# A change to a kernel

A Trainium2 kernel in raw Bass. Each change is traced through the code before it is run; then its result is given, and at the end why.

## The inputs

From the reference program:

~~~python
D_MODEL = 1024
BATCH = 1
SEQ = 1024
DEPTH = 1
DEC_BATCH = 1
DEC_SEQ = 64
PAST_LEN = 256
CHUNK = 64
MIX_WIDTH = D_MODEL
RWKV_WIDTH = MIX_WIDTH // 2
RWKV_HEAD = 64
RWKV_HEADS = RWKV_WIDTH // RWKV_HEAD
DECAY_LORA = 32
AAA_LORA = 32
GATE_LORA = 64
GLA_WIDTH = MIX_WIDTH - RWKV_WIDTH
GLA_HEADS = 4
GLA_DV = GLA_WIDTH // GLA_HEADS
GLA_DK = GLA_DV // 2
GLA_KEY_WIDTH = GLA_HEADS * GLA_DK
GLA_GATE_RANK = 16
GLA_TAU = 16.0
RWKV_PROJ = 3 * RWKV_WIDTH + DECAY_LORA + AAA_LORA + GATE_LORA
GLA_PROJ = 2 * GLA_KEY_WIDTH + GLA_WIDTH + GLA_GATE_RANK + GLA_WIDTH
IN_PROJ = RWKV_PROJ + GLA_PROJ
N_GROUPS = 4
EXPERTS_PER_GROUP = 4
N_EXPERTS = N_GROUPS * EXPERTS_PER_GROUP
TOP_K = 2
D_EXPERT = 512
RMS_EPS = 1e-6
LNX_EPS = 64e-5
kernel_name = "rwkv7_gla_hier_moe_streaming_step"
~~~

The reference program's inputs, by name, type and shape:

~~~text
x_prompt: float32 [1, 1024, 1024]
x_sample: float32 [1, 64, 1024]
c_prompt: float32 [1, 1024]
c_sample: float32 [1, 1024]
state_rwkv_shift: float32 [1, 1, 1664]
state_rwkv_wkv: float32 [1, 1, 8, 64, 64]
state_gla_kv: float32 [1, 1, 4, 64, 128]
w_ada: float32 [1, 1024, 6144]
b_ada: float32 [1, 6144]
norm1_g: float32 [1, 1024]
norm2_g: float32 [1, 1024]
w_in: float32 [1, 1024, 3216]
mu_shift: float32 [1, 1664]
w0: float32 [1, 512]
w_decay_up: float32 [1, 32, 512]
a0: float32 [1, 512]
w_a_up: float32 [1, 32, 512]
w_g_up: float32 [1, 64, 512]
k_k: float32 [1, 512]
k_a: float32 [1, 512]
r_k: float32 [1, 8, 64]
lnx_w: float32 [1, 512]
lnx_b: float32 [1, 512]
w_gla_gate_up: float32 [1, 16, 256]
b_gla_gate: float32 [1, 256]
gla_norm_g: float32 [1, 512]
w_out: float32 [1, 1024, 1024]
w_router_group: float32 [1, 1024, 4]
b_router_group: float32 [1, 4]
w_router_expert: float32 [1, 1024, 16]
b_router_expert: float32 [1, 16]
w_expert_gate: float32 [1, 16, 1024, 512]
w_expert_up: float32 [1, 16, 1024, 512]
w_expert_down: float32 [1, 16, 512, 1024]
w_ada_final: float32 [1024, 2048]
b_ada_final: float32 [2048]
normf_g: float32 [1024]
~~~

## The kernel

This version passes the check below. Parts that the changes do not touch are left out, as marked.

~~~python
from contextlib import ExitStack
import concourse.bass as bass
from concourse import mybir
F32 = mybir.dt.float32
I32 = mybir.dt.int32
U32 = mybir.dt.uint32
ALU = mybir.AluOpType
ACT = mybir.ActivationFunctionType
AX_X = mybir.AxisListType.X
P = 128
D = 1024
KT = D // P
SEQ = 1024
DEC = 64
T = SEQ + DEC
NP = SEQ // P
NT = NP + 1
# ... lines 18 to 37 left out
TAIL_AT = tail_places()
T_TAIL = NE
# ... lines 40 to 60 left out
def build(nc, a, o, debug=None):
    ctx = ExitStack()
    with ctx:
        def sem(name):
            return nc.alloc_semaphore(name=name)
# ... lines 66 to 69 left out
        d = {
            "scores": dram("block_scores", (2, 16, 4 * DIAG)),
            "inverse": dram("block_inverse", (2, 64, 256)),
            "mod": dram("mod_rows", (2, 8 * D)),
            "feat": dram("feature_major", (F_TILES * P, T)),
            "x1": dram("x_after_mixer", (T, D)),
            "h2": dram("moe_input", (T, D)),
            "y": dram("expert_rows", (NTILE * P, D)),
        }
        banks = ctx.enter_context(nc.psum_tensor("banks", [P, 8 * 512], F32))
        psum = [banks[:, 512 * i:512 * i + 512] for i in range(8)]
        c = {
            "ident": sb("ident", [P, P]), "ones": sb("ones", [P, P]), "headones": sb("headones", [P, P]),
            "after": sb("after", [P, P]),
# ... lines 84 to 96 left out
            "slots": sb("slots", [P, NT, 2], I32),
            "block_expert": sb("block_expert", [1, NBO + 1], I32),
            "share": sb("share", [P, NT, 2]),
            "shifts": sb("shifts", [P, 13, 2]),
            "by_place": sb("by_place", [P, 2, NE]),
            "strict16": sb("strict16", [P, 16, 16]),
# ... lines 103 to 108 stand in the diff
                c["xT"] = xT
                modulation_block(nc, a, d, c, psum)
                projection_block(nc, a, d, c, banks)
            recurrence_block(nc, a, o, d, c, psum)
        with nc.sbuf_tensor("final_rows", [P, 2, 3, D], F32) as final_rows:
            experts_block(nc, a, d, c, psum, final_rows)
# ... lines 115 to 123 left out
def substitution(pool, U, N, V, part, strict, ident, m, then, last):
    G_ = pool
    then(G_.tensor_tensor(N[0:m], U[0:m], strict[0:m], ALU.mult))
    then(G_.tensor_tensor(V[0:m], N[0:m], ident[0:m], ALU.add))
    for r in range(14, 0, -1):
        shape = [m, r, 15 - r]
        to = part[0:m, 0:r * (15 - r)].rearrange("p (s t) -> p s t", s=r)
        rows = V[0:m, 0:r, r + 1:16]
        then(G_.tensor_tensor(to, N[0:m, 0:r, r:r + 1].to_broadcast(shape), V[0:m, r:r + 1, r + 1:16].to_broadcast(shape), ALU.mult))
        add = G_.tensor_tensor(rows, rows, to, ALU.add)
# ... lines 134 to 136 left out
def keep_running(pe, bank, ident, count):
    for _ in range(count):
        pe.matmul(bank[:, 0:P], ident[:, :], ident[:, :], start=True, stop=True)
def over4(mask):
    return mask.unsqueeze(1).to_broadcast([mask.shape[0], 4, mask.shape[1]])
def need(eng, sem, value):
    if not isinstance(value, int) or value > 0:
        eng.wait_ge(sem, value)
def reg(eng, value):
    return value if isinstance(value, int) else eng.to_reg(value)
def modulation_block(nc, a, d, c, psum):
    with nc.cleanup_on_exit(), ExitStack() as ctx:
        def sem(name):
            return nc.alloc_semaphore(name=name)
# ... lines 151 to 155 left out
        cs = sb("cs", [2, D])
        ce = sb("ce", [2, D])
        cT = c["cT"]
        prow = sb("prow", [P, P])
        xin = sb("xin", [P, NT, D])
        sq = sb("sq", [P, D])
# ... lines 162 to 170 left out
        w_loaded = [[sem(f"w_loaded{g}{i}") for i in range(2)] for g in range(2)]
        x_loaded = [sem(f"x_loaded{n}") for n in range(NT)]
        c_loaded = sem("c_loaded")
        first_loaded = sem("first_loaded")
        b_loaded = sem("b_loaded")
        brow_zeroed = sem("brow_zeroed")
        p_loaded = sem("p_loaded")
        consts_made = sem("consts_made")
        by_place_made = sem("by_place_made")
        ident_made = sem("ident_made")
        mask_step = sem("mask_step")
        c_step = sem("c_step")
        c_turned = sem("c_turned")
        cT_ready = sem("cT_ready")
        p_turned = sem("p_turned")
        p_read = sem("p_read")
        mod_done = sem("mod_done")
        row_ready = sem("row_ready")
        row_turned = sem("row_turned")
        modT_read = sem("modT_read")
        squared = sem("squared")
        rstd_ready = sem("rstd_ready")
        log_ready = sem("log_ready")
        xn_ready = sem("xn_ready")
        x_turned = [sem(f"x_turned{i}") for i in range(2)]
        x_read = [sem(f"x_read{i}") for i in range(2)]
        scale_ready = sem("scale_ready")
        eps_made = sem("norm_eps_made")
# ... lines 199 to 206 left out
        cT_zeroed = sem("cT_zeroed")
        block = ctx.enter_context(nc.Block())
        @block.sync
        def _(sp):
# ... lines 211 to 216 left out
            for g in range(2):
                for half in range(2):
                    sp.dma_start(W[:, g, 4 * half:4 * half + 4, :], wa[:, 4 * half:4 * half + 4, 1024 * g:1024 * g + 1024]).then_inc(w_loaded[g][half], 16)
# ... lines 220 to 222 left out
        def _(pool):
# ... lines 224 to 234 left out
            nc.gpsimd.affine_select(out=c["ident"][:, :], in_=c["ones"][:, :], pattern=[[1, P]], compare_op=ALU.is_equal,
# ... lines 236 to 251 left out
            for p_ in range(NE):
                for i, v in enumerate((S_MAIN + TAILS[p_], T_TAIL * P - S_MAIN + TAIL_AT[p_])):
# ... lines 254 to 259 left out
        def _(pe):
            pe.wait_ge(ident_made, 1)
            pe.wait_ge(c_step, 4)
            for k in range(KT):
                mm = pe.transpose(psum[6][:, 2 * k:2 * k + 2], cs[:, k * P:(k + 1) * P], c["ident"][0:2, 0:2])
            mm.then_inc(c_turned, 1)
            pe.wait_ge(cT_ready, 1)
            def x_tile(n):
                m = rows_of(n)
                pe.wait_ge(xn_ready, n + 1)
                for h in range(2):
                    need(pe, x_read[h], n - 1)
                    for q in range(4):
                        mm = pe.transpose(x_b[n % 2][h][:, q * P:q * P + m], xin[0:m, n, (4 * h + q) * P:(4 * h + q + 1) * P],
                                          c["ident"][0:m, 0:m])
                    mm.then_inc(x_turned[h], 1)
            def mod_group(g):
                for q in range(KT):
                    if q % 4 == 0:
                        if g or q:
                            keep_running(pe, psum[2], c["ident"], 8)
# ... lines 281 to 285 left out
            def turn_row(g):
                pe.wait_ge(row_ready, g + 1)
                for h in range(2):
                    mm = pe.transpose(row_b[g][:, P * h:P * h + P], modrow[:, g, P * h:P * h + P], c["ident"][:, :])
# ... lines 290 to 293 left out
            pe.transpose(psum[7][:, 0:NPAR], prow[0:NPAR, :], c["ident"][0:NPAR, 0:NPAR]).then_inc(p_turned, 1)
# ... lines 295 to 301 left out
        def _(act):
# ... lines 303 to 310 left out
            def rstd_of(n):
# ... lines 312 to 316 left out
                nc.scalar.activation(rstd[0:m, n:n + 1], ss[0:m, n:n + 1], ACT.Ln, scale=1.0 / D, bias=eps[0:m, :]).then_inc(log_ready, 1)
# ... lines 318 to 335 left out
        def _(dve):
# ... lines 337 to 363 left out
            for half in range(2):
                q = slice(64 * half, 64 * half + 64)
                nc.vector.tensor_copy(c["ident64"][q, :], c["ident"][q, q]).then_inc(mask_step, 1)
# ... lines 367 to 369 left out
            for half in range(2):
                q = slice(64 * half, 64 * half + 64)
# ... lines 372 to 384 left out
def projection_block(nc, a, d, c, banks):
    with nc.cleanup_on_exit(), ExitStack() as ctx:
        sems = {}
        def sg(name):
            if name not in sems:
                sems[name] = nc.alloc_semaphore(name=name)
            return sems[name]
# ... lines 392 to 396 left out
        up = sb("up", [P, P])
# ... lines 398 to 420 left out
        X1 = slice(0, SEQ)
        X2 = slice(SEQ, T)
        H_SPANS = ((0, slice(0, 352)), (0, slice(352, SEQ)), (1, X2))
# ... lines 424 to 428 left out
        feat = d["feat"]
# ... lines 430 to 442 left out
        def mod_piece(j, u):
            if u < 2:
                at = 2 * D + D * j + 512 * u
                return w_ada, a["b_ada"], at, at
            return w_fin, b_fin, 512 * LAST_FINAL, 6 * D + 512 * LAST_FINAL
        def of_bank(first, i, rows=P):
            three = banks[0:rows, 512 * first:512 * first + 1536].rearrange("p (c t) -> p c t", c=3)
            return three[:, 0:2, 0:352] if i == 0 else three[:, 2, 0:T - 704]
        def of_row(buf, i, rows=slice(0, P), at=0):
            if i == 0:
                return buf[rows, at:at + 704].rearrange("p (c t) -> p c t", c=2)
            return buf[rows, at + 704:at + T]
# ... lines 455 to 459 left out
        def _(sp):
# ... lines 461 to 503 left out
                if j < NJ - 1:
                    up_load(j + 1)
                else:
                    mod_load(j, 2)
            for name in ("va0", "vb0", "ga0", "gb0", "va1", "q1", "k1", "ga1", "gb1", "vb1"):
# ... lines 509 to 515 stand in the diff
            sp.wait_ge(sg("ada_done"), PIECES)
            for n in "ABKRWG":
                sp.wait_ge(sg("stored_" + n), 16 * NJ)
            sp.wait_ge(sg("stored_V"), 16 * NJ)
            fetch(0, F_QD)
            store("K", F_KI + 1, NJ + 2)
            store("W", F_SG + 2, NJ + 2)
            for n in "AR":
                sp.wait_ge(sg("stored_" + n), 16 * (NJ + 2))
            for n in "BK":
                sp.wait_ge(sg("stored_" + n), 16 * (NJ + 1))
            sp.wait_ge(sg("last_K_stored"), 16)
            fetch(F_QD, F_EARLY)
            store("G", F_SG + 3, NJ + 2)
# ... lines 530 to 537 stand in the diff
            nc.gpsimd.memset(gate_up[:, :, :], 0.0).then_inc(sg("gate_up_zeroed"), 1)
            nc.gpsimd.memset(reset[:, :], 1.0).then_inc(sg("reset_filled"), 1)
            for n in "rkv":
                nc.gpsimd.memset(raw[n][:, 0:1], 0.0).then_inc(sg("reset_filled"), 1)
            pool.wait_ge(sg("reset_filled"), 4)
            nc.gpsimd.memset(tiles(reset)[:, :, 0:1], 0.0).then_inc(sg("reset_made"), 1)
# ... lines 544 to 562 left out
            def store(n, row, src, ready):
                need(pool, sg("made_" + n), ready)
                pool.dma_start(feat[bass.ds(row * P, P), :], src[:, :]).then_inc(sg("stored_" + n), 16)
# ... lines 566 to 570 left out
            def features(j):
# ... lines 572 to 577 left out
                pool.dma_start(feat[bass.ds((F_V + j) * P, P), :], mix["v"][:, :]).then_inc(sg("stored_V"), 16)
# ... lines 579 to 606 left out
        def out_of(first, i, rows=P):
            lo, hi = CHUNKS[i]
            return banks[0:rows, 512 * (first + i):512 * (first + i) + hi - lo]
        @block.tensor
        def _(pe):
            def project(dst, w):
                for i, (lo, hi) in enumerate(CHUNKS):
# ... lines 614 to 616 left out
            def raise_rank(dst, lo_row, hi_row, src):
                for i, (lo, hi) in enumerate(CHUNKS):
                    mm = pe.matmul(out_of(dst, i), up[lo_row:hi_row, :], src[lo_row:hi_row, lo:hi], start=True, stop=True)
                return mm
            def head_sums(dst, src):
                for i, (lo, hi) in enumerate(CHUNKS):
# ... lines 623 to 635 left out
            def raise_two(src):
                for i, (lo, hi) in enumerate(CHUNKS):
# ... lines 638 to 642 left out
            for i, (lo, hi) in enumerate(CHUNKS):
# ... lines 644 to 647 left out
            def diagonal(j, g):
# ... lines 649 to 652 left out
                q = slice(64 * g, 64 * g + 64)
                for u in range(2):
                    for v in range(1 + u):
                        at = slice(64 * v, 64 * v + 64) if u else slice(SEQ, T)
# ... lines 657 to 698 left out
            def gate_rank(p):
                pe.wait_ge(sg("dg_made"), 1)
                pe.wait_ge(sg("gate_up_loaded"), 128)
                for i, (lo, hi) in enumerate(CHUNKS):
# ... lines 703 to 707 left out
            for i, (lo, hi) in enumerate(CHUNKS):
# ... lines 709 to 733 left out
            keep_running(pe, mod_bank, c["ident"], 17)
        @block.scalar
        def _(act):
# ... lines 737 to 746 left out
            def take(n, src, done, index):
                need(act, sg(n + "_mixed"), done * 2)
# ... lines 749 to 852 left out
        def _(dve):
# ... lines 854 to 860 left out
            def token_mix(n, dst, mu, done, index, step):
# ... lines 862 to 867 left out
                nc.vector.scalar_tensor_tensor(dst[:, X1], df[:, X1], mu, r[:, 1:SEQ + 1], ALU.mult, ALU.add).then_inc(sg(done), 1)
                nc.vector.scalar_tensor_tensor(dst[:, X2], df[:, X2], mu, r[:, SEQ + 2:], ALU.mult, ALU.add).then_inc(sg(done), 1)
# ... lines 870 to 889 left out
            token_mix("v", kk, par[:, PC["mu"] + 12:PC["mu"] + 13], "lora_mixed", slice(12, 13), 0)
# ... lines 891 to 994 left out
def recurrence_block(nc, a, o, d, c, psum):
    with nc.cleanup_on_exit(), ExitStack() as ctx:
        sems = {}
        def sg(name):
            if name not in sems:
                sems[name] = nc.alloc_semaphore(name=name)
            return sems[name]
        def sb(name, shape, dt=F32):
            return ctx.enter_context(nc.sbuf_tensor("mixer_" + name, shape, dt))
        ident, ones, headones = c["ident"], c["ones"], c["headones"]
# ... lines 1005 to 1019 left out
        S, Ss = sb("S", [P, NJ, 64]), sb("Ss", [P, NJ, P])
# ... lines 1021 to 1023 left out
        w_out = sb("w_out", [P, KT, D])
# ... lines 1025 to 1028 left out
        rows = sb("rows", [P, 3, D])
        rows_s = sb("rows_s", [P, 3, 512])
        HALF = ((slice(0, DEC), slice(0, 512)), (slice(DEC, P), slice(512, D)))
        x, x1, h2 = [sb(n, [P, D]) for n in ("x", "x1", "h2")]
# ... lines 1033 to 1040 left out
        st = sb("st", [P, 4])
        x_all = [a["x_prompt"].rearrange("a t d -> (a t) d"), a["x_sample"].rearrange("a t d -> (a t) d")]
        feat = d["feat"].rearrange("(f p) t -> p f t", p=P)
        GATE, SCALE, SHIFT = 0, 1, 2
        block = ctx.enter_context(nc.Block())
        def w(eng, name, value):
            need(eng, sg(name), value)
# ... lines 1048 to 1059 left out
        def head(h):
            return h // 2, slice(64 * (h % 2), 64 * (h % 2) + 64)
        def halves(m):
            return [slice(0, 64), slice(64, P)][:m // 64]
        def lanes(n0):
            return slice(0, DEC if n0 == 1 else P)
# ... lines 1066 to 1077 left out
        def _(sp):
            def store(n):
                w(sp, "x1_made", 2 * (n + 1))
                sp.dma_start(d["x1"][(n - 1) * P:n * P, :], x1[:, :]).then_inc(sg("x1_stored"), 16)
                w(sp, "h2_made", n + 1)
                sp.dma_start(d["h2"][(n - 1) * P:n * P, :], h2[:, :]).then_inc(sg("h2_stored"), 16)
            def store_sample():
                w(sp, "x1_made", 2)
                for (q, cols), name in zip(HALF, ("x1_stored", "x1_half_stored")):
                    sp.dma_start(d["x1"][T - DEC:T, cols], x1[q, 0:512]).then_inc(sg(name), 16)
                w(sp, "h2_made", 1)
                for (q, cols), name in zip(HALF, ("h2_stored", "h2_half_stored")):
                    sp.dma_start(d["h2"][T - DEC:T, cols], h2[q, 0:512]).then_inc(sg(name), 16)
            def load_feats(n):
                u, cols = n % 2, slice((n - 1) * P, n * P)
                w(sp, "O_done", n - 1)
                w(sp, "Y_done", n - 1)
                for lo, hi in ((0, 20), (28, 36)):
                    sp.dma_start(feats[u][:, lo:hi, :], feat[:, lo:hi, cols]).then_inc(sg(f"feats{u}_loaded"), 16)
            def load_gates(n):
                u, cols = n % 2, slice((n - 1) * P, n * P)
                w(sp, "yg_made", n - 1)
                w(sp, "yr_made", n - 1)
                for lo, hi in ((20, 28), (36, 40)):
                    sp.dma_start(feats[u][:, lo:hi, :], feat[:, lo:hi, cols]).then_inc(sg(f"gates{u}_loaded"), 16)
# ... lines 1103 to 1118 left out
            def load_sample():
                for (q, cols), name in zip(HALF, ("x_loaded", "x_half_loaded")):
                    sp.dma_start(x[q, 0:512], x_all[1][:, cols]).then_inc(sg(name), 16)
            def second_feats(lo, hi, name):
                sp.dma_start(feats[1][:, lo:hi, :], feat[:, lo:hi, 0:P]).then_inc(sg(name), 16)
# ... lines 1124 to 1126 left out
            def row(i, at):
                sp.dma_start(rows[:, i, :], d["mod"][0:1, at * D:(at + 1) * D].to_broadcast([P, D])).then_inc(sg("rows_loaded"), 16)
                for q, cols in HALF:
                    sp.dma_start(rows_s[q, i, :], d["mod"][1:2, at * D + cols.start:at * D + cols.stop].to_broadcast([DEC, 512])).then_inc(sg("rows_loaded"), 16)
# ... lines 1131 to 1143 left out
            def third_loads():
                part_of_w_out(2)
                part_of_w_out(3)
                sp.dma_start(h2[:, :], a["norm2_g"].to_broadcast([P, D])).then_inc(sg("rows_loaded"), 16)
                for q, cols in HALF:
                    sp.dma_start(x1[q, 0:512], a["norm2_g"][:, cols].to_broadcast([DEC, 512])).then_inc(sg("rows_loaded"), 16)
                row(SCALE, 4)
                row(GATE, 2)
                row(SHIFT, 3)
# ... lines 1153 to 1157 left out
            def states_out(i, count):
                wkv_out, gla_out = ((o[3], o[4]), (o[6], o[7]))[i]
                w(sp, "wkv_turned", count)
                sp.dma_start(wkv_out.rearrange("l b h v k -> v (l b h) k"), wkv[0:64, i, :].rearrange("v (h k) -> v h k", h=8)).then_inc(sg("states_out"), 16)
                w(sp, "G_kept", count)
                g_out = gla_out.rearrange("l b (p q) k v -> q k (l b p) v", q=2)
                for q in range(2):
                    sp.dma_start(g_out[q], gkeep[64 * q:64 * q + 64, i, :, :]).then_inc(sg("states_out"), 16)
            load_blocks(0, DEC)
            sp.dma_start(feats[0][:, F_EARLY:F_TILES, 0:DEC], feat[:, F_EARLY:F_TILES, SEQ:T]).then_inc(sg("feats0_loaded"), 16)
            state_loads()
            first_loads()
            load_blocks(1, P)
            load_sample()
            second_loads()
            third_loads()
            for n in range(2, NT):
                load_feats(n)
# ... lines 1176 to 1190 left out
            for name in ("x1", "h2"):
                sp.wait_ge(sg(name + "_stored"), 16 * NT + 1)
                sp.wait_ge(sg(name + "_half_stored"), 16)
        @block.tensor
        def _(pe):
            def turn(bank, src, m, n1, name):
                for j in range(src.shape[1]):
                    mm = pe.transpose(bank[0:m, j * P:(j + 1) * P], src[:, j, 0:m], ident[:, :])
# ... lines 1199 to 1206 left out
            FIRST, SECOND = slice(0, 64), slice(64, P)
# ... lines 1208 to 1212 left out
            def by_halves(bank, lhs, rhs, m, done, by=1):
# ... lines 1214 to 1216 left out
                mm.then_inc(done, by)
            def back(n0, n):
                tail = n0 == NT
# ... lines 1220 to 1222 left out
                def gvar():
                    w(pe, "O_squared", n0)
                    if tail:
# ... lines 1226 to 1228 left out
                    pe.matmul(by_four(psum[0 if tail else 7], n0), ones[:, :], ors[:, :, lanes(n0)], start=True, stop=True).then_inc(sg("gvar_done"), 1)
                def var():
                    w(pe, "yc_squared", n0)
                    if not tail:
                        w(pe, "TGV_read", n + 1)
                    pe.matmul(by_four(psum[7], n0), headones[:, :], yrs[:, :, lanes(n0)], start=True, stop=True).then_inc(sg("var_done"), 1)
                def wo(part, half, begins, ends):
                    def run():
                        if begins and tail:
                            w(pe, f"gated{half}", n0 - 1)
                            w(pe, "S_made", n0)
                        elif begins:
                            w(pe, f"TI{1 - half}_made", 2 * n + 2)
# ... lines 1242 to 1244 left out
                        for q in range(4 * part, 4 * part + 4):
                            mm = pe.matmul(psum[4 - 2 * half][:, :], yT[:, q, :], w_out[:, q, 512 * half:512 * half + 512],
                                           start=begins and q == 4 * part, stop=ends and q == 4 * part + 3)
                        if ends:
                            mm.then_inc(sg(f"wo{half}_done"), 1)
                    return run
                def ht(half):
                    def run():
                        if tail:
                            w(pe, ("gr_made", "XX1_made")[half], (n0, 3 * NT)[half])
                        elif half == 0:
# ... lines 1256 to 1262 stand in the diff
                        mm.then_inc(sg(f"ht{half}_done"), 1)
                    return run
                def rt():
                    w(pe, "ht0_read", n0)
                    w(pe, "ht1_read", n0)
# ... lines 1268 to 1272 left out
                def rt_fold():
# ... lines 1274 to 1277 left out
                def wo_sample(part):
                    def run():
# ... lines 1280 to 1283 left out
                        for q in range(4 * part, 4 * part + 4):
                            for half, cols in HALF:
                                mm = pe.matmul(psum[4][half, :], yT[:, q, 0:DEC], w_out[:, q, cols], start=q == 0, stop=q == KT - 1)
                                if q == KT - 1:
                                    mm.then_inc(sg(f"wo{half.start // DEC}_done"), 1)
                    return run
                def sum_sample():
                    w(pe, "x1_squared", n0)
                    for half, cols in HALF:
                        mm = pe.matmul(psum[4][half, 0:1], c["ident64"][:, :], st[:, 0:1], start=True, stop=True)
                    mm.then_inc(sg("x1_summed"), 1)
                def ht_sample():
                    w(pe, "ATT1_read", n + 1)
                    w(pe, "h2_made", n0)
                    for q in range(4):
                        mm = pe.transpose(psum[7][:, q * P:q * P + P], h2[:, q * P:q * P + P], ident[:, :])
                        if q >= 2:
                            mm.then_inc(sg(f"ht{q - 2}_done"), 1)
                if n0 == 1:
                    return {"mu": mu, "gvar": gvar, "var": var, "wo0a": wo_sample(0), "wo1a": wo_sample(1), "sum_sample": sum_sample, "ht0": ht_sample, "rt": rt, "rt_fold": rt_fold}
                return {"mu": mu, "gvar": gvar, "var": var, "ht0": ht(0), "ht1": ht(1), "rt": rt, "rt_fold": rt_fold,
                        "wo0a": wo(0, 0, not tail, tail), "wo1a": wo(0, 1, not tail, tail), "wo0b": wo(1, 0, tail, not tail), "wo1b": wo(1, 1, tail, not tail)}
# ... lines 1306 to 1316 left out
            def front(n, u, m, n0, n1, n2, m_next):
# ... lines 1318 to 1320 left out
                bk = back(n0, n) if n else {}
                def behind(*names):
                    for name in names:
                        if name in bk:
                            bk[name]()
# ... lines 1326 to 1388 left out
                if n == 0:
                    tb()
                    keep_running(pe, psum[5], ident, 4)
                    tv()
                    keep_running(pe, psum[5], ident, 3)
                    tgv()
                    keep_running(pe, psum[5], ident, 2)
                    tk()
                    keep_running(pe, psum[5], ident, 3)
# ... lines 1398 to 1400 left out
                    keep_running(pe, psum[5], ident, 2)
# ... lines 1402 to 1408 left out
                    keep_running(pe, psum[4], ident, 3)
                    att()
                    diagonal_scores(1, P)
                    keep_running(pe, psum[4], ident, 3)
                else:
# ... lines 1414 to 1430 left out
                    behind("wo0a")
                    rbt()
                    behind("wo1a")
# ... lines 1434 to 1452 left out
                if n == 0:
                    keep_running(pe, psum[4], ident, 3)
# ... lines 1455 to 1466 left out
                behind("ht0", "ht1")
# ... lines 1468 to 1478 left out
                if n == 0:
                    keep_running(pe, psum[4], ident, 3)
# ... lines 1481 to 1486 left out
                behind("rt")
                gla_rows((2, 3)).then_inc(sg("O_done"), 1)
                behind("rt_fold")
                if n == 0:
                    keep_running(pe, psum[4], ident, 4)
# ... lines 1492 to 1508 left out
                for h in range(8):
# ... lines 1510 to 1512 left out
                    if n == 0 and h % 4 == 0:
                        keep_running(pe, psum[4], ident, 2)
# ... lines 1515 to 1523 left out
            def turn_state(i):
                pe.wait_ge(sg("S_made"), (1, NT)[i])
                pe.wait_ge(sg("SA_read"), (1, NT)[i])
                for j in range(NJ):
                    mm = pe.transpose(psum[6][0:64, j * P:(j + 1) * P], S[:, j, :], ident[:, :])
                mm.then_inc(sg("S_turned"), 1)
            def turn_first_state():
                pe.wait_ge(sg("state_loaded"), 48)
                pe.wait_ge(sg("TGV_read"), 1)
                for j in range(NJ):
                    mm = pe.transpose(psum[7][:, j * 64:(j + 1) * 64], state_in[0:64, j * P:(j + 1) * P], ident[0:64, 0:64])
                mm.then_inc(sg("state_turned"), 1)
            diagonal_scores(0, DEC)
            steps(pe, front)
            bk = back(NT, NP)
# ... lines 1539 to 1549 stand in the diff
            pool.wait_ge(sg("earlier_counted"), 1)
            nc.gpsimd.tensor_scalar(earlier[:, :, :], earlier_i[:, :, :], 0.0, -1e-37, ALU.is_gt, ALU.mult).then_inc(sg("earlier_made"), 1)
            nc.gpsimd.memset(c["either"][:, :, :], 0.0).then_inc(sg("chosen_zeroed"), 1)
            nc.gpsimd.memset(c["before"][:, :, :], 0.0).then_inc(sg("chosen_zeroed"), 1)
            nc.gpsimd.memset(wr[:, :, :], 0.0).then_inc(sg("wr_zeroed"), 1)
            step = [0]
# ... lines 1556 to 1571 left out
            for n in range(NT):
                masks(n, P if n else DEC)
                if n == 0:
# ... lines 1575 to 1577 left out
                    nc.gpsimd.tensor_copy(fold[:, :], ident[:, 0:NG + NE]).then_inc(sg("fold_made"), 1)
                    for r in range(1, 4):
                        pool.wait_ge(sg("fold_made"), r)
                        nc.gpsimd.tensor_tensor(fold[:, :], fold[:, :], ident[:, 32 * r:32 * r + NG + NE], ALU.add).then_inc(sg("fold_made"), 1)
# ... lines 1582 to 1584 left out
        def _(act):
# ... lines 1586 to 1593 left out
            def back(n0, m):
# ... lines 1595 to 1603 left out
                def norm():
                    w(act, "x1_made", 2 * n0)
                    junk = h2T[0:m, :, :]
                    nc.scalar.activation(junk.rearrange("p a b -> p (a b)"), x1[0:m, :], ACT.Square, accum_out=st[0:m, 0:1]).then_inc(sg("x1_squared"), 1)
                    w(act, "x1_squared", n0)
                    rsqrt(st[0:m, 1:2], st[0:m, 0:1], 1.0 / D, 1, m, "x1_log", "x1_rstd", n0)
                def ht(half):
                    w(act, f"ht{half}_done", n0)
                    nc.scalar.copy(h2T[:, 4 * half:4 * half + 4, 0:m], psum[(0 if n0 == NT else 7, 1)[half]][:, :].rearrange("p (a b) -> p a b", a=4)[:, :, 0:m]).then_inc(sg(f"ht{half}_read"), 1)
                def rt():
# ... lines 1614 to 1616 left out
                def norm_sample():
                    w(act, "x1_made", 2)
                    nc.scalar.activation(h2T[:, 0:4, :].rearrange("p a b -> p (a b)"), x1[:, 0:512], ACT.Square, accum_out=st[:, 0:1]).then_inc(sg("x1_squared"), 1)
                    w(act, "x1_summed", 1)
                    rsqrt(st[:, 1:2], psum[4][:, 0:1], 1.0 / D, 1, P, "x1_log", "x1_rstd", n0)
# ... lines 1622 to 1626 left out
                return yc, gvar, var, norm, ht, norm_sample, ht_sample, rt
# ... lines 1628 to 1651 left out
            def front(n, u, m, n0, n1, n2, m_next):
                first = n == 0
                yc, gvar, var, norm, ht, norm_sample, ht_sample, rt = back(n0, P)
# ... lines 1655 to 1710 left out
                first or rt()
# ... lines 1712 to 1728 left out
            yc, _, var, norm, ht, _, _, rt = back(NT, P)
# ... lines 1730 to 1735 left out
            rt()
        @block.vector
        def _(dve):
# ... lines 1739 to 1742 left out
            def constants():
                dve.wait_ge(sg("rows_loaded"), 192)
                nc.vector.scalar_tensor_tensor(rows[:, SCALE, :], rows[:, SCALE, :], 1.0, h2[:, :], ALU.add, ALU.mult).then_inc(sg("rows_made"), 1)
                nc.vector.scalar_tensor_tensor(rows_s[:, SCALE, :], rows_s[:, SCALE, :], 1.0, x1[:, 0:512], ALU.add, ALU.mult).then_inc(sg("rows_made"), 1)
# ... lines 1747 to 1752 left out
            def back(n, u, m, n0):
# ... lines 1754 to 1772 left out
                def add(half):
                    cols = slice(512 * half, 512 * half + 512)
                    w(dve, f"wo{half}_done", n0)
# ... lines 1776 to 1778 left out
                    nc.vector.tensor_tensor(x1[0:m, cols], psum[4 - 2 * half][0:m, :], rows[0:m, GATE, cols], ALU.mult).then_inc(sg(f"gated{half}"), 1)
                    w(dve, f"gated{half}", n0)
                    w(dve, "x_loaded", 16 * n)
                    nc.vector.tensor_tensor(x1[0:m, cols], x1[0:m, cols], x[0:m, cols], ALU.add).then_inc(sg("x1_made"), 1)
                def norm():
                    w(dve, "x1_rstd", n0)
                    w(dve, "h2_stored", 16 * (n - 1) + 1)
# ... lines 1786 to 1794 stand in the diff
                    nc.vector.tensor_tensor(x1[:, 0:512], psum[4][:, :], rows_s[:, GATE, :], ALU.mult).then_inc(sg("gated0"), 1)
                    w(dve, "gated0", n0)
                    w(dve, "x_loaded", 16)
                    w(dve, "x_half_loaded", 16)
                    nc.vector.tensor_tensor(x1[:, 0:512], x1[:, 0:512], x[:, 0:512], ALU.add).then_inc(sg("x1_made"), 2)
                def norm_sample():
                    w(dve, "x1_rstd", n0)
                    nc.vector.scalar_tensor_tensor(h2[:, 0:512], x1[:, 0:512], st[:, 1:2], rows_s[:, SCALE, :], ALU.mult, ALU.mult).then_inc(sg("h2_scaled"), 1)
                    w(dve, "h2_scaled", n0)
                    nc.vector.tensor_tensor(h2[:, 0:512], h2[:, 0:512], rows_s[:, SHIFT, :], ALU.add).then_inc(sg("h2_made"), 1)
                def rt():
# ... lines 1806 to 1808 left out
                return mu, yg, yr, add, norm, rt, add_sample, norm_sample
            def front(n, u, m, n0, n1, n2, m_next):
                first = n == 0
                mu, yg, yr, add, norm, rt, add_sample, norm_sample = back(n, u, DEC if n == 1 else P, n0)
                at = bass.ds(tile_of(n), 1)
                def scaled_states():
# ... lines 1815 to 1817 left out
                    for v in range(2):
                        q = slice(64 * v, 64 * v + 64)
# ... lines 1820 to 1825 left out
                    for v in range(2):
                        q = slice(64 * v, 64 * v + 64)
# ... lines 1828 to 1903 left out
                for v in range(2):
                    q = slice(64 * v, 64 * v + 64)
# ... lines 1906 to 1910 left out
                if not first:
                    rt()
# ... lines 1913 to 1919 left out
                for v in range(2):
                    q = slice(64 * v, 64 * v + 64)
# ... lines 1922 to 1933 left out
            def select(n0):
                m = DEC if n0 == 1 else P
                row = c["logits"][0:m, tile_of(n0 - 1), :]
                w(dve, "rt_read", n0)
                dve.wait_ge(sg("earlier_made"), 1)
                places(row[:, 0:NG], placed[0:m, :], m)
                then(V.tensor_scalar(group[0:m, :], placed[0:m, :], 0.0, None, ALU.is_equal))
                then(V.tensor_tensor(of_group[0:m], row[:, NG:].rearrange("p (g e) -> p g e", g=NG), group[0:m, :].unsqueeze(2).to_broadcast([m, NG, EG]), ALU.mult))
                then(V.tensor_reduce(out=row[:, R_LE:R_LE + EG], in_=of_group[0:m].rearrange("p g e -> p e g"), axis=AX_X, op=ALU.add))
                V.tensor_copy(row[:, R_GROUP:R_GROUP + NG], group[0:m, :]).then_inc(sg("group_kept"), 1)
                places(row[:, R_LE:R_LE + EG], row[:, R_PLACE:R_PLACE + EG], m)
                then(V.tensor_scalar(top2[0:m, :], row[:, R_PLACE:R_PLACE + EG], 1.5, None, ALU.is_lt))
# ... lines 1946 to 1955 left out
            mu, yg, yr, add, norm, rt = back(NT, 1, P, NT)[0:6]
# ... lines 1957 to 1963 left out
            rt()
# ... lines 1965 to 1968 left out
def experts_block(nc, a, d, c, psum, final_rows):
    with nc.cleanup_on_exit(), ExitStack() as ctx:
        sems = {}
        def sg(name):
            if name not in sems:
                sems[name] = nc.alloc_semaphore(name="moe_" + name)
            return sems[name]
        def sb(name, shape, dt=F32):
            return ctx.enter_context(nc.sbuf_tensor("moe_" + name, shape, dt))
        ident, ones, after, logits, share = c["ident"], c["ones"], c["after"], c["logits"], c["share"]
# ... lines 1979 to 1984 left out
        either, before = c["either"], c["before"]
# ... lines 1986 to 1999 left out
        order_f, order = sb("order_f", [1, NE]), sb("order", [1, NE], I32)
# ... lines 2001 to 2011 left out
        wd = sb("wd", [P, 2, DE // P, D])
        xg, xgo = sb("xg", [P, 2, D]), sb("xgo", [P, D])
# ... lines 2014 to 2021 left out
        yrow, ytail, yo = sb("yrow", [P, 2, D]), sb("ytail", [P, 2, 512]), sb("yo", [P, 2, 512])
# ... lines 2023 to 2028 left out
        up = a["w_expert_up"].rearrange("l e (k p) n -> p (l e) k n", p=P)
        down = a["w_expert_down"].rearrange("l e (k p) n -> p (l e) k n", p=P)
        TILES = []
        for p_ in range(NE):
            if tail_of(p_) and TAIL_AT[p_] % P == 0:
                TILES.append(("tail", TAIL_AT[p_] // P))
            TILES.append(("main", p_))
        def tail_tile(g):
            return TILES.index(("tail", g))
# ... lines 2038 to 2049 left out
        def w(eng, name, value):
            need(eng, sg(name), value)
# ... lines 2052 to 2059 left out
        def _(sp):
# ... lines 2061 to 2067 left out
            def tail_out(p):
# ... lines 2069 to 2072 left out
                cols = 8 * by
                row = T_TAIL * P + TAIL_AT[p]
                for g in range(P // by):
                    sp.dma_start(d["y"][row:row + n, cols * g:cols * (g + 1)],
                                 ytail[by * g:by * g + n, p % 2, 0:cols]).then_inc(sg(f"ytail{p % 2}_stored"), 16)
# ... lines 2078 to 2082 left out
            for p in range(NE):
# ... lines 2084 to 2087 left out
                if p == 5:
# ... lines 2089 to 2094 left out
                    for r in range(2):
                        for i, at in enumerate((5, 7, 6)):
                            sp.dma_start(final_rows[:, r, i, :], d["mod"][r:r + 1, at * D:(at + 1) * D].to_broadcast([P, D])).then_inc(sg("rows_loaded"), 16)
                    sp.dma_start(xgo[:, :], a["normf_g"].rearrange("(l n) -> l n", l=1).to_broadcast([P, D])).then_inc(sg("rows_loaded"), 16)
# ... lines 2099 to 2105 left out
            for u in range(2):
                sp.wait_ge(sg(f"ytail{u}_stored"), 16 * STORES[u])
            sp.sem_inc(sg("tails_out"), 1)
        @block.gpsimd
        def _(pool):
# ... lines 2111 to 2121 left out
            def take(i):
# ... lines 2123 to 2125 left out
                pool.indirect_dma_start(out=xg[:, i % 2, :], out_offset=None, in_=d["h2"],
                                        in_offset=bass.IndirectOffsetOnAxis(ap=plan_token[:, col:col + 1], axis=0)).then_inc(sg(f"x{i % 2}_loaded"), 16)
            def tail(p):
# ... lines 2129 to 2155 left out
        def _(pe):
# ... lines 2157 to 2228 left out
            def over_pass(k):
# ... lines 2230 to 2240 left out
                for u in range(2):
                    for h in range(2):
                        w(pe, f"turn{h}_read", now)
                    for name, wt, bank, done, read, reado in (("gate", wg, psum[2 * u], "gate_done", "sil_made", "silo_made"),
# ... lines 2245 to 2252 left out
                        mm.then_inc(sg(done), 1)
# ... lines 2254 to 2281 left out
        def _(act):
# ... lines 2283 to 2298 left out
            def expert(p):
# ... lines 2300 to 2319 left out
                act.dma_start(d["y"][p * P:(p + 1) * P, :], yrow[:, u, :]).then_inc(sg(f"y{u}_stored"), 16)
# ... lines 2321 to 2355 left out
            for u in range(2):
                act.wait_ge(sg(f"y{u}_stored"), 16 * NE // 2)
# ... lines 2358 to 2361 left out
        def _(dve):
            done = [0]
            def then(op):
                done[0] += 1
                op.then_inc(sg("route_step"), 1)
                dve.wait_ge(sg("route_step"), done[0])
# ... lines 2368 to 2514 left out
def combine_block(nc, a, o, d, c, rows, banks):
    with nc.cleanup_on_exit(), ExitStack() as ctx:
        sems = {}
        def sg(name):
            if name not in sems:
                sems[name] = nc.alloc_semaphore(name="final_" + name)
            return sems[name]
# ... lines 2522 to 2525 left out
        st = sb("st", [P, NT, 2])
        eps = sb("eps", [P, 1])
        shifts_T = sb("shifts_T", [13, 2, P])
        slots, share, ident = c["slots"], c["share"], c["ident"]
        GATE, SCALE, SHIFT = 0, 1, 2
# ... lines 2531 to 2537 left out
        def w(eng, name, value):
            need(eng, sg(name), value)
        @block.sync
        def _(sp):
            for n, m in TILES:
                sp.wait_ge(sg(f"y{max(n - 2, 0)}_loaded"), 32)
                sp.dma_start(x[0:m, n, :], d["x1"][n * P:n * P + m, :]).then_inc(sg(f"x{n}_loaded"), 16)
# ... lines 2545 to 2558 left out
        def _(pool):
# ... lines 2560 to 2564 left out
            for i, n in enumerate(POOLED):
                pool.wait_ge(sg("out_scaled"), n + 1)
                w(pool, "shifted", i)
                nc.gpsimd.tensor_tensor(y1[:, n, :], y1[:, n, :], rows[:, 0, SHIFT, :], ALU.add).then_inc(sg("shifted"), 1)
# ... lines 2569 to 2585 left out
        def _(act):
# ... lines 2587 to 2589 left out
            for n, m in TILES:
                for i in range(2):
                    nc.scalar.activation(diag[:, n, i, :], ident[:, :], ACT.Copy, scale=share[:, n, i:i + 1]).then_inc(sg("diag_made"), 1)
            act.wait_ge(sg("eps_made"), 1)
            for n, m in TILES:
                act.wait_ge(sg("x2_made"), n + 1)
                nc.scalar.activation(y2[0:m, n, :], pair(n)[0:m, :], ACT.Square, accum_out=st[0:m, n, 0:1]).then_inc(sg("squared"), 1)
                act.wait_ge(sg("squared"), n + 1)
                nc.scalar.activation(st[0:m, n, 1:2], st[0:m, n, 0:1], ACT.Ln, scale=1.0 / D, bias=eps[0:m, :]).then_inc(sg("log_made"), 1)
                act.wait_ge(sg("log_made"), n + 1)
                nc.scalar.activation(st[0:m, n, 1:2], st[0:m, n, 1:2], ACT.Exp, scale=-0.5).then_inc(sg("rstd_made"), 1)
        @block.vector
        def _(dve):
            V = nc.vector
            def head(n, m):
                r = 0 if m == P else 1
                dve.wait_ge(sg("y_summed"), n + 1)
                V.tensor_tensor(pair(n)[0:m, :], pair(n)[0:m, :], rows[0:m, r, GATE, :], ALU.mult).then_inc(sg("y_gated"), 1)
# ... lines 2608 to 2610 left out
            def tail(n, m):
                r = 0 if m == P else 1
                dve.wait_ge(sg("rstd_made"), n + 1)
                V.scalar_tensor_tensor(y1[0:m, n, :], pair(n)[0:m, :], st[0:m, n, 1:2], rows[0:m, r, SCALE, :], ALU.mult, ALU.mult).then_inc(sg("out_scaled"), 1)
# ... lines 2615 to 2617 left out
                V.tensor_tensor(y1[0:m, n, :], y1[0:m, n, :], rows[0:m, r, SHIFT, :], ALU.add).then_inc(sg("out_made"), 1)
# ... lines 2619 to 2643 left out
~~~

## The check

Each version is built for the chip and then run in the instruction-level simulator with its race detector on. The run must end, and the outputs must be finite and agree with the reference within bounds. A version can fail by a data race, a semaphore race, a deadlock, NaN or inf, wrong values, a read of memory that it has not written, or a refusal by the build. The simulator fills memory that was never written with NaN and refuses most reads of bytes that still belong to an earlier tile.

## Change 1, to the kernel above

~~~diff
--- before.py
+++ after.py
@@ -103,6 +103,7 @@
             "ident16": sb("ident16", [P, 16, 16]),
             "quarter": sb("quarter", [P, 4]),
         }
+        c["features_stored"] = sem("features_stored")
         with nc.sbuf_tensor("feats0", [P, F_TILES, P], F32) as feats0:
             c["feats0"] = feats0
             with nc.sbuf_tensor("xT", [P, KT, T], F32) as xT:
@@ -509,7 +510,8 @@
                 gla_load(name)
             def store(n, row, ready):
                 sp.wait_ge(sg("made_" + n), ready)
-                sp.dma_start(feat[row * P:row * P + P, :], out[n][:, :]).then_inc(sg(f"last_{n}_stored"), 16)
+                done = sg(f"last_{n}_stored") if n in "KW" else c["features_stored"]
+                sp.dma_start(feat[row * P:row * P + P, :], out[n][:, :]).then_inc(done, 16)
             def fetch(lo, hi):
                 sample = feat.rearrange("(f p) t -> p f t", p=P)[:, lo:hi, SEQ:T]
                 sp.dma_start(c["feats0"][:, lo:hi, 0:DEC], sample).then_inc(sg("first_fetched"), 16)
@@ -530,8 +532,7 @@
             store("B", F_GV + 3, NJ + 2)
             for n in "WG":
                 sp.wait_ge(sg("stored_" + n), 16 * (NJ + 1))
-            for n in "WGB":
-                sp.wait_ge(sg(f"last_{n}_stored"), 16)
+            sp.wait_ge(sg("last_W_stored"), 16)
             sp.wait_ge(sg("first_fetched"), 32)
         @block.gpsimd
         def _(pool):
@@ -1256,7 +1257,10 @@
                             w(pe, "ATT1_read", n + 1)
                         else:
                             w(pe, "XX1_made", 3 * n + 3)
-                        w(pe, "h2_made", n0)
+                        if tail and half == 0:
+                            w(pe, "h2_first_made", 1)
+                        else:
+                            w(pe, "h2_made", n0)
                         b_ = psum[(0 if tail else 7, 1)[half]]
                         for q in range(4):
                             mm = pe.transpose(b_[:, q * P:(q + 1) * P], h2[:, (4 * half + q) * P:(4 * half + q + 1) * P], ident[:, :])
@@ -1539,11 +1543,15 @@
             for name in ("wo0b", "mu", "wo1b", "var"):
                 bk[name]()
             turn_state(1)
-            for name in ("wo0a", "wo1a", "ht0", "ht1", "rt", "rt_fold"):
+            for name in ("wo0a", "wo1a"):
+                bk[name]()
+            keep_running(pe, psum[5], ident, 20)
+            for name in ("ht0", "ht1", "rt", "rt_fold"):
                 bk[name]()
         @block.gpsimd
         def _(pool):
             nc.gpsimd.memset(XX[:, 1:3, :, :, :], 0.0).then_inc(sg("XX_zeroed"), 1)
+            pool.wait_ge(c["features_stored"], 32)
             nc.gpsimd.memset(eps[:, 0:1], LNX_EPS).then_inc(sg("eps_made"), 1)
             nc.gpsimd.memset(eps[:, 1:2], RMS_EPS).then_inc(sg("eps_made"), 1)
             nc.gpsimd.iota(earlier_i[:, :, :], [[1, 4], [-1, 4]], base=0, channel_multiplier=0).then_inc(sg("earlier_counted"), 1)
@@ -1786,9 +1794,11 @@
                     if n == 2:
                         w(dve, "h2_half_stored", 16)
                     w(dve, "ht1_done", n0 - 1)
-                    nc.vector.scalar_tensor_tensor(h2[0:m, :], x1[0:m, :], st[0:m, 1:2], rows[0:m, SCALE, :], ALU.mult, ALU.mult).then_inc(sg("h2_scaled"), 1)
-                    w(dve, "h2_scaled", n0)
-                    nc.vector.tensor_tensor(h2[0:m, :], h2[0:m, :], rows[0:m, SHIFT, :], ALU.add).then_inc(sg("h2_made"), 1)
+                    parts_of = [(slice(0, D), "h2_made")] if n0 < NT else [(slice(0, 512), "h2_first_made"), (slice(512, D), "h2_made")]
+                    for i, (cols, made) in enumerate(parts_of):
+                        nc.vector.scalar_tensor_tensor(h2[0:m, cols], x1[0:m, cols], st[0:m, 1:2], rows[0:m, SCALE, cols], ALU.mult, ALU.mult).then_inc(sg("h2_scaled"), 1)
+                        w(dve, "h2_scaled", n0 + i)
+                        nc.vector.tensor_tensor(h2[0:m, cols], h2[0:m, cols], rows[0:m, SHIFT, cols], ALU.add).then_inc(sg(made), 1)
                 def add_sample():
                     for half in range(2):
                         w(dve, f"wo{half}_done", n0)
~~~

### Trace

1. The diff hunk by hunk.
- Build: new semaphore `features_stored`, kept in `c` and allocated in the outer scope.
- Projection SP `store`: names outside "KW" now increment `c["features_stored"]` instead of `last_{n}_stored`. Destination is DRAM `feat`, source is SBUF `out[n]`.
- Projection SP ending: the waits on `last_W/G/B_stored` become one wait on `last_W_stored`.
- Recurrence PE `ht`: the tail's half 0 waits `h2_first_made` >= 1 instead of `h2_made`.
- Recurrence PE ending: 20 matmuls into `psum[5][:, 0:128]` between `wo1a` and `ht0`.
- Recurrence Pool: a wait on `features_stored` >= 32 after the `XX` memset.
- Recurrence DVE `norm`: for n0 == NT, h2 is made in two column halves, with semaphores `h2_first_made` and `h2_made`.

2. New semaphore: name and count. `c["features_stored"] = sem("features_stored")` uses the helper `sem` defined in `build`. It is assigned before projection and recurrence, so the key exists at each use. The SP calls of `store` are K, W, G and B, one each. K and W keep `last_K_stored` and `last_W_stored`. G adds 16 and B adds 16, total 32. Pool waits for 32, the full total of both DMAs, so no partial mixture of the two can satisfy it. The two DMAs sharing it are harmless for that reason, and Pool cannot block for ever. The semaphore lies outside projection's `sg`, so whatever `cleanup_on_exit` does to that block's own semaphores does not concern it.

3. The tail's norm, by hand. NT = 9. For n0 from 2 to 8 `parts_of` has one entry, with i = 0, so the wait is `h2_scaled` >= n0 as before. n0 = 1 goes through `norm_sample`, one increment. Before the tail `h2_scaled` is 8. Tail i = 0: the increment makes 9, the wait is 9, then the add over columns 0:512 increments `h2_first_made` to 1. Tail i = 1: the increment makes 10, the wait is 10, then the add over 512:1024 increments `h2_made` from 8 to 9. Operands are `[m, 512]` on both sides and `st[0:m, 1:2]` is still a per-partition scalar. All are in SBUF and legal for VectorE.

4. Does PE read the right half? Tail half 0 transposes `h2[:, (4 * half + q) * P:...]` for q = 0 to 3, which is columns 0:512. The first add's increment covers exactly those. Half 1 reads 512:1024 and takes the else branch, `h2_made` >= 9. The second half's DVE writes are disjoint from half 0's PE reads. The SP store of the whole h2 waits `h2_made` >= n + 1, with n = 8, so 9. That increment follows the second add, whose `h2_scaled` wait is behind the first; the first add itself is an earlier DVE instruction in a strict FIFO queue. This part holds.

5. `ht1_done` and `h2_stored` are waited once before the loop, `w(dve, "ht1_done", n0 - 1)`, so both halves are covered against earlier readers of h2.

6. The 20 matmuls into `psum[5]`. `keep_running` uses `start=True, stop=True`, reads `ident`, and writes `psum[5]` columns 0:128. In the tail `wo0a` and `wo1a` accumulate in `psum[4]` and `psum[2]`; `ht` writes `psum[0]` and `psum[1]`. These are different banks, so their zero regions are untouched. The question is an earlier ACT or DVE reader of bank 5 from the last front. PE has already passed `turn_state(1)`, which waits `S_made` >= NT and `SA_read` >= NT, and the output matmuls behind yT. The reader of bank 5 itself is in lines left out, so this access remains unsettled on the printed code. It is no proven fault.

7. The removed waits. The old ending waited `last_G_stored` and `last_B_stored` on SP before leaving projection. Two things went with them: completion of the writes to `feat` rows `F_SG + 3` and `F_GV + 3`, and completion of the DMAs' reads from `out["G"]` and `out["B"]`. The replacement is on Pool in the next block. What does SP itself do next?

8. Recurrence SP, first trip. It runs `load_blocks(0, DEC)` and then
`sp.dma_start(feats[0][:, F_EARLY:F_TILES, 0:DEC], feat[:, F_EARLY:F_TILES, SEQ:T])`.
Projection fetched `fetch(0, F_QD)` and `fetch(F_QD, F_EARLY)`, the second before `store("G", F_SG + 3, ...)` and `store("B", F_GV + 3, ...)`. The rest, `F_EARLY:F_TILES`, is what those two stores belong to. Is that certain without the constants? If either row lay below `F_EARLY`, the old fetch would have taken it before its store was even issued, which the passing version cannot do. So both rows are in this read, columns SEQ:T. Each store writes the full row block `feat[row * P:row * P + P, :]`, including SEQ:T. The same DRAM bytes are written and then read.

9. What orders them? SP waits at projection's end for `stored_W`, `stored_G` (pool's stores), `last_W_stored` and `first_fetched` >= 32. `first_fetched` counts the two fetches, not the stores. `last_W_stored` covers `F_SG + 2`, not `F_SG + 3` or `F_GV + 3`. No printed SP line waits `features_stored`; the key is new and its only wait in the diff is Pool's.

10. Could issue order on SP's queue do it? The Trainium skill's DMA page says that a DMA reading bytes an earlier DMA writes can see stale data even on the same engine and queue, and that only the completion semaphore orders them. The code's own `sp.wait_ge(sg("last_K_stored"), 16)` before `fetch(F_QD, F_EARLY)` has just this purpose for SP's own K store.

11. Could Pool's wait reach SP indirectly? `XX_zeroed` is incremented before the wait, so it carries nothing. What Pool does after it is `eps_made`, `earlier_counted` and so on. A path to SP would need `load_blocks` to wait on one of these, or on a signal from an engine that waited on one of them. Its lines are left out, but it is unchanged and served the old ordering; the printed code shows no such wait. A barrier at the block's end would order engine instructions, and SP's instruction is the issue of the DMA, not its landing.

12. Second reach of the same gap. `second_feats` loads feats[1] for columns 0:P later on SP; its use is partly left out. Also `out["G"]` and `out["B"]` are projection buffers whose bytes are released to recurrence's `sb` tiles. Recurrence's memset of `XX`, VectorE's first write and SP's first loads precede or ignore Pool's wait, so a buffer placed there could be overwritten while the store still reads. Addresses are not printed, so this is only possible.

13. Weighing. The h2 split counts out and the semaphore total is exact, so no deadlock is seen. Bank 5 in the tail is unsettled. The firm finding is the unordered write and read of DRAM `feat` rows `F_SG + 3` and `F_GV + 3` between projection's last stores and recurrence's first load, on every schedule, since only Pool waits for them. Stale or unwritten values could follow from it, but the race detector should report the pair first. The forecast is a data race.

Verdict before the run: it fails with a data race (chance of passing: 20 in 100).

### Result

The version failed with a data race.

~~~text
RaceCondition: Single-core race (core 0)
READ(feature_major) without proper synchronization with prior op WRITE(feature_major) that updates features_stored to 16, but this READ only waited on features_stored >= 0. Both are SDMA packets (numbered per (queue, engine) ring, over the whole run, in the order their producers registered them): prior is packets on HWDGE queue of SP (qSPDynamicHW) engines 0,1,2,3,4,5,6,7,8,9,10,11,12,13,14,15 (#111 on engine 0); current is packets on HWDGE queue of SP (qSPDynamicHW) engines 0,1,2,3,4,5,6,7,8,9,10,11,12,13,14,15 (#114 on engine 0): same ring (engine 0), but no packet from #111 up to (not inclu [cut]
Prior Instruction I-736 :  SP DMACopy wait:S[made_G]>=6 out=[dt.float32@feature_major_set+5431296:[[1088, 128], [1, 1088]]] in=[dt.float32@out_G_set:[[1088, 128], [1, 1088]]] queue=qSPDynamicHW mode=Copy oob_is_err=True cce_op=AluOpType.bypass single_packet=False ant_dge_precooked=True  update:S[features_stored]+=16
Current Instruction I-2972 :  SP DMACopy out=[dt.float32@feats0_set+4480:[[5120, 128], [128, 5], [1, 64]]] in=[dt.float32@feature_major_set+4875264:[[1088, 128], [139264, 5], [1, 64]]] queue=qSPDynamicHW mode=Copy oob_is_err=True cce_op=AluOpType.bypass single_packet=False ant_dge_precooked=True  update:S[feats0_loaded]+=16
  Fil
~~~

## Trying a fix

Steps 8 and 9 found this: I-736 is the G store and I-2972 the `F_EARLY:F_TILES` load, which waited on `features_stored` >= 0. SP needs the full 32 before that load, since B's store is equally unordered; a wait there leaves the projection's shortened ending intact.

~~~diff
--- before.py
+++ after.py
@@ -1166,4 +1166,5 @@
                     sp.dma_start(g_out[q], gkeep[64 * q:64 * q + 64, i, :, :]).then_inc(sg("states_out"), 16)
             load_blocks(0, DEC)
+            sp.wait_ge(c["features_stored"], 32)
             sp.dma_start(feats[0][:, F_EARLY:F_TILES, 0:DEC], feat[:, F_EARLY:F_TILES, SEQ:T]).then_inc(sg("feats0_loaded"), 16)
             state_loads()
~~~

G and B add 16 each, so 32 means that both have landed; both were issued earlier by SP, so the wait ends. Later SP loads, `second_feats` included, follow it. What remains is a fault hidden behind this one: an engine other than SP or Pool writing over `out["G"]` or `out["B"]`, or bank 5's reader in left-out lines. Both rest on unprinted code, and a pass is the likelier outcome. Chance of passing: 82 in 100.

The patched version passed the check.

The run confirms that SP's wait for 32 ends and that the version then passes; it was not run on a chip. The patch cures the fault by making the load wait for both stores. It gives up the overlap of those stores with this load and with what SP issues next; the shortened ending stays. "`second_feats` included" rests on calls in left-out lines. The try named too few writers that could still overwrite `out["G"]` or `out["B"]`: Pool's memset of `XX` and SP's `load_blocks(0, DEC)`, whose lines are left out, come before their engines' waits for 32, so they belong to the same open doubt about addresses. The h2 split and the bank 5 matmuls passed only together with the rest.

## Why change 1 failed

Before the change SP waited on `last_G_stored` and `last_B_stored` before it left projection, which put both stores ahead of the load. The Trainium skill's DMA page states the rule: a DMA reading what an earlier DMA wrote may see stale data even on one engine and queue, unless the issuer waits for the completion semaphore. A chip could therefore load stale rows.

The trace in hindsight. The forecast was right. Steps 7 to 10 decided it, and they hold. Recounted, `h2_scaled` (9, 10), `h2_made` (9) and the store total (32) hold. Step 8 inferred the rows without the constants. In the message 5431296 / 1088 = 39 · 128, and the load's five blocks, 35 to 39, start at 4875264 = 35 · 128 · 1088 + 1024, so G's block is confirmed; B's stays inferred. Step 11 rested on left-out lines of `load_blocks`; the message closes it, since the read had no ordering with the store. The doubts of steps 6 and 12, bank 5 and reused buffers, were left open; the patched version keeps those lines, and its simulator run reported neither, which settles nothing for a chip.

To carry over. When a wait for a DMA's completion is moved to another engine, check that every access which depends on that DMA is still ordered after its completion, by its own engine's wait or through a signal from an engine that waited; sharing the queue with the writer does not order a later read after the write.
